# A change to a kernel

A Trainium2 kernel in raw Bass. Each change is traced through the code before it is run; then its result is given, and at the end why.

## The inputs

From the reference program:

~~~python
D_MODEL = 1024
BATCH = 1
SEQ = 1024
DEPTH = 1
MIX_WIDTH = D_MODEL
PLE_DIM = 256
DA_WIDTH = MIX_WIDTH // 2
DA_HEADS = 4
DA_V_DIM = DA_WIDTH // DA_HEADS
DA_HEAD_DIM = DA_V_DIM // 2
ROT_DIM = DA_HEAD_DIM // 4
ROPE_THETA = 500000.0
Q_BLOCK = 128
HG_WIDTH = MIX_WIDTH - DA_WIDTH
HG_HEADS = 4
HG_KEY_DIM = HG_WIDTH // HG_HEADS
HG_VAL_DIM = HG_WIDTH // HG_HEADS
CHUNK = 64
D_FF = 2816
CONV_WIDTH = 3
EPS = 1e-6
IN_SPLIT_SIZES = (
    DA_HEADS * 2 * DA_HEAD_DIM,
    DA_HEADS * 2 * DA_HEAD_DIM,
    DA_HEADS * DA_V_DIM,
    HG_HEADS * HG_KEY_DIM,
    HG_HEADS * HG_KEY_DIM,
    HG_HEADS * HG_KEY_DIM,
    HG_HEADS * HG_VAL_DIM,
    HG_HEADS * HG_VAL_DIM,
)
IN_COLS = sum(IN_SPLIT_SIZES)
IN_SPLIT_POINTS = tuple(int(c) for c in np.cumsum(IN_SPLIT_SIZES)[:-1])
HEAD_DIM = 64
CONV_HEADS = 4
ATTN_HEADS = 8
SGU_HEADS = 4
CONV_W = CONV_HEADS * HEAD_DIM
ATTN_W = ATTN_HEADS * HEAD_DIM
SGU_W = SGU_HEADS * HEAD_DIM
D_MIX = CONV_W + ATTN_W + SGU_W
def setup_inputs(seed=0):
    out = dict(first_inputs(seed))
    for name, value in second_inputs(seed + 1).items():
        if name != "x":
            out[name + "_2"] = value
    return out
def setup_inputs(seed=0):
    import zlib
    import numpy as np
    out = dict(_drawn_inputs(seed))
    spreads = {}
    factors = {'lam_q1': 64.0,
     'hg_lb_gamma': 3.104,
     'ffn_conv_b': 5.149,
     'norm_ple_g': 6.537,
     'q_norm_g_2': 5.144,
     'k_norm_g_2': 7.132,
     'sgu_norm_g_2': 6.376,
     'sgu_b_2': 4.696,
     'norm3_g_2': 36.358}
    for name, (base, spread) in spreads.items():
        noise = np.random.default_rng([zlib.crc32(name.encode()), seed]).standard_normal(out[name].shape)
        drawn = base * np.exp(spread * noise) if base else spread * noise
        out[name] = jnp.asarray(drawn.astype(out[name].dtype))
    for name, factor in factors.items():
        out[name] = (out[name] * factor).astype(out[name].dtype)
    return out
~~~

## The kernel

This version passes the check below. Parts that the changes do not touch are left out, as marked.

~~~python
import itertools
from contextlib import ExitStack
import numpy as np
import concourse.bass as bass
from concourse import mybir
F32 = mybir.dt.float32
F32R = mybir.dt.float32r
I32 = mybir.dt.int32
ALU = mybir.AluOpType
ACT = mybir.ActivationFunctionType
AX_X = mybir.AxisListType.X
P = 128
T = 1024
HALF = 512
KT = 8
# ... lines 16 to 24 left out
TWO_PI = 2.0 * np.pi
# ... lines 26 to 91 left out
class Plan:
    def __init__(self, turn, n_pairs, depths, prior, orders):
        self.turn, self.n_pairs = turn, n_pairs
        m0 = [sum(depths[:g]) for g in range(len(depths))]
        self.groups = [list(range(m, m + d)) for m, d in zip(m0, depths)]
# ... lines 97 to 108 left out
        self.index = {kind: n for n, kind in enumerate(self.kinds)}
        self.depth_of = {m: jj for ms in self.groups for jj, m in enumerate(ms)}
        self.group_of = {m: g for g, ms in enumerate(self.groups) for m in ms}
        self.slot = [[o for first, o in orders if n >= first][-1][n % 4] for n in range(self.entries)]
        self.before = [max([m for m in range(n) if self.slot[m] == self.slot[n]], default=None)
                       for n in range(self.entries)]
# ... lines 115 to 120 left out
        for g, ms in enumerate(self.groups):
# ... lines 122 to 152 left out
        for ms in self.groups:
            for jj, m in enumerate(ms):
# ... lines 155 to 185 left out
MAGIC = 1.5 * 2.0**23
_c2 = np.floor((TWO_PI - 6.28125) * 2.0**20) / 2.0**20
TURN = (6.28125, float(_c2), float(np.float32(TWO_PI - 6.28125 - _c2)))
# ... lines 189 to 235 left out
def bass_two_blocks(nc, io):
    ctx = ExitStack()
    with ctx:
        def at(name, cols, off, dt=F32, parts=P):
            shape = [parts, *cols] if isinstance(cols, tuple) else [parts, cols]
            return nc.alloc_sbuf_tensor_at(name, shape, dt, offset=SBUF_BASE + off)
        def sem(name):
            return ctx.enter_context(nc.semaphore(name))
        KB = 1024
# ... lines 245 to 259 left out
        CST = TMP + 8256 + 8192
        ident = at("ident", P, CST)
        cst = at("cst", 104, CST + 512)
# ... lines 263 to 270 left out
        one = cst[:, 0:1]
        invf = cst[:, 4:5]
        lower_rows, upper_rows = cst[:, 72:104], cst[:, 56:88]
        heads = (cst[:, 24:56], cst[:, 8:40])
        S0 = 64 * KB
        spread = at("spread", T, -15 * KB)
        spread_g = at("spread_g", T, (64 + 48) * KB)
        xpart = [at(f"part{k}", T, (16 + 4 * k if k < 4 else 32 + 4 * k) * KB) for k in range(KT)]
        ma_hi = [at(f"ma_hi{k}", T, o * KB, F32R) for k, o in enumerate((-15, -11, -7, 64))]
        ma_lo = [at(f"ma_lo{k}", T, (128 + 4 * k) * KB, F32R) for k in range(HEADS)]
        mg_hi = [at(f"mg_hi{k}", T, S0 + o * KB, F32R) for k, o in enumerate((8, 12, 36, 52))]
        mg_lo = [at(f"mg_lo{k}", T, S0 + o * KB, F32R) for k, o in enumerate((4, 32, 48, 24))]
# ... lines 283 to 290 left out
        dvt = at("dvt", (KT, P), S0 + 12 * KB)
        de0 = at("de0", (2, T), S0 + 16 * KB)
        de1 = at("de1", T, S0 + 24 * KB)
        dwt = at("dwt", (2, HALF), S0 + 32 * KB)
# ... lines 295 to 303 stand in the diff
        posi = at("posi", 64, S0 + 57 * KB, mybir.dt.int32)
        turn_ = [at("turn_sin", 64, S0 + 58 * KB), at("turn_cos", 64, S0 + 58 * KB + 256),
                 at("turn_neg", 64, S0 + 58 * KB + 512)]
        hq = [at("hq_even", T, S0), at("hq_odd", T, TMP)]
        hz = [[at("hzf_even", T, S0 + 4 * KB), at("hzb_even", T, S0 + 8 * KB)],
              [at("hzf_odd", T, TMP + 4 * KB), at("hzb_odd", T, TMP + 8256 + 4096)]]
        hv = at("hv", T, S0 + 12 * KB)
        hg = at("hg", T, S0 + 16 * KB)
        hvt = at("hvt", (KT, P), S0 + 20 * KB)
# ... lines 313 to 350 left out
        p_raw = [at(f"p_raw{k}", T, S0 + o * KB) for k, o in enumerate((32, 56))]
        e_hi = at("e_hi", (PT, T), S0 + 40 * KB, F32R)
        e_lo_ = [at(f"e_lo_{k}", T, S0 + o * KB, F32R) for k, o in enumerate((32, 56))]
# ... lines 354 to 358 left out
        class Operands:
            def __init__(self, name, places, squares, ring_at, stage_at, raw_at, sum_at):
                self.comb = [[at(f"{name}_comb{n}{j}", (4, HALF), pl[n] * KB, F32R) for n in range(2)]
                             for j, pl in enumerate(places)]
                self.stage = [at(f"{name}_stage{j}", (4, HALF), pl[1] * KB) for j, pl in enumerate(places)]
                self.lower = [[at(f"{name}_lower{n}{j}", T, pl[2 + n] * KB, F32R) for n in range(2)]
                              for j, pl in enumerate(places)]
                self.first = [[at(f"{name}_first{n}{j}", HALF, pl[4 + n] * KB, F32R) for n in range(2)]
                              for j, pl in enumerate(places)]
                self.square = [at(f"{name}_square{t}", T, squares[t] * KB) for t in range(2)]
                self.ring = [[at(f"{name}_ring{n}{r}", (3, HALF), o[n] * KB, F32R) for n in range(2)]
                             for r, o in enumerate(ring_at)]
                self.wait_ = [at(f"{name}_wait{r}", (3, HALF), o * KB) for r, o in enumerate(stage_at)]
                self.raw = [quarter] + [[at(f"{name}_raw{jj}{i}", HALF, o * KB)[:, :] for i, o in enumerate(os)]
                                        for jj, os in enumerate(raw_at)]
                self.sums = [asum, chunk] + [at(f"{name}_sum{jj}", HALF, o * KB) for jj, o in enumerate(sum_at)]
# ... lines 375 to 418 left out
        hidden = [nc.dram_tensor(f"hidden{ff.turn}", (ff.n_mids, P, 7, HALF), F32, kind="Internal").ap()
# ... lines 420 to 423 left out
        param_in = sem("param_in")
# ... lines 425 to 433 left out
        h_lo = sem("h_lo")
# ... lines 435 to 447 left out
        rstd_ready = sem("rstd_ready")
        dve_step = sem("dve_step")
        act_step = sem("act_step")
# ... lines 451 to 457 stand in the diff
        cs_out = sem("cs_out")
        cs_in = sem("cs_in")
        z_clear = sem("z_clear")
        z_in = sem("z_in")
        swap_dma = sem("swap_dma")
# ... lines 463 to 559 left out
        @block.sync
        def _(sp_):
            for k in range(KT):
                sp_.dma_start(x[:, k, :], io["x"][:, k, :]).then_inc(x_in[k], 16)
# ... lines 564 to 571 stand in the diff
                sp_.dma_start(w_raw[:, u % 2, :], io["w_mix"][u]).then_inc(w_in[u % 2], 16)
            for u in range(2, 5):
                load_mix(u)
            for n, order in enumerate((2, 0, 1)):
                sp_.wait_ge(cs_ready, n + 1)
                sp_.dma_start(rope[order].rearrange("f (b t) -> (f b) t", t=64), turn_[order][:, :]
# ... lines 578 to 587 left out
            def swap_rows(h, i):
# ... lines 589 to 596 left out
                for r in (0, 64):
                    sp_.dma_start(ang[r:r + 8, :], dq[h % 2][r + 8:r + 16, t, :]).then_inc(swap_dma, 16)
                    sp_.dma_start(ang[r + 8:r + 16, :], dq[h % 2][r:r + 8, t, :]).then_inc(swap_dma, 16)
# ... lines 600 to 605 left out
            def spread_factors(n):
                i = SPREAD.index(n)
                sp_.wait_ge(st_inv, n + 1)
                sp_.dma_start(factors[i], rsm[0:P:16, :]).then_inc(fac_out, 16)
                sp_.wait_ge(fac_out, 16 * (i + 1))
                sp_.wait_ge(mix_ready, i)
                if i >= HEADS:
# ... lines 613 to 618 stand in the diff
                swap_rows(h, 0)
                load_mix(U_DA + 3 * h + 4)
                if h > 1:
                    spread_factors(N_DA + h - 2)
# ... lines 623 to 627 left out
            def weights(name, u0, n, cols=(T, T), first=0, skip=0):
                src = io[name]
# ... lines 630 to 637 left out
            def load_quarter(ff, name, q, i):
# ... lines 639 to 653 left out
                sp_.dma_start(quarter[i], io[name][2 * q + i // 2, :, i % 2 * HALF:(i % 2 + 1) * HALF]
# ... lines 655 to 659 left out
            for k in range(2 * KT):
                u = U_OUT + k
                sp_.wait_ge(w_split, u - 1)
                sp_.dma_start(w_raw[:, u % 2, 0:HALF], io["w_out"][k]).then_inc(w_in[u % 2], 16)
# ... lines 664 to 667 left out
                if 1 <= k <= KT:
                    sp_.dma_start(xpart[k - 1][:, :], io["x"][:, KORD[k - 1], :]).then_inc(x_in[k - 1], 16)
# ... lines 670 to 672 left out
            def load_down(ff, of, name, m, i):
# ... lines 674 to 695 left out
                src = io[name][2 * m + i % 2, :, i // 2 * HALF:(i // 2 + 1) * HALF]
                done = quarter_in[i] if jj == 0 else raw_in[jj - 1][i]
                sp_.dma_start(of.raw[jj][i], src).then_inc(done, 16)
            def store_hidden(ff, m):
                sp_.wait_ge(hid_comb, ff.mid0 + m + 1)
                dst = hidden[ff.turn][m]
                sp_.dma_start(dst[:, 0:4, :], hcomb[:, :, :]).then_inc(hid_out, 16)
                sp_.dma_start(dst[:, 4, :], hbuf[:, 0, 0:HALF]).then_inc(hid_out, 16)
                sp_.dma_start(dst[:, 5:7, :].rearrange("p a b -> p (a b)"), hbuf[:, 1, :]).then_inc(hid_out, 16)
# ... lines 705 to 717 left out
            def load_emb(ff, name, v, h):
# ... lines 719 to 730 left out
                sp_.dma_start(quarter[2 + h], io[name][v, :, h * HALF:(h + 1) * HALF]
                              ).then_inc(quarter_in[2 + h], 16)
            def load_p(ff, name, k):
                sp_.wait_ge(f_full, ff.done(ff.n_pairs - 1, E_S1))
                sp_.dma_start(p_raw[k][:, :], io[name][:, k, :]).then_inc(p_in[k], 16)
            def feed_forward_weights(ff, of, first, second, p_name, emb_name, u0):
# ... lines 737 to 762 left out
                for g, ms in enumerate(ff.groups):
# ... lines 764 to 771 left out
                for u in range(u0, u0 + 2):
                    sp_.wait_ge(e_lo, (ff.emb_entry(1, 1) if u > u0 else ff.down_entry(ff.groups[-1][-1], E_S4)) + 1)
                    sp_.dma_start(w_raw[:, u % 2, :], io[emb_name][NE + u - u0]).then_inc(w_in[u % 2], 16)
            feed_forward_weights(FF1, of1, "w_gu", "w_dn", "p", "w_ple", U_PLE)
            weights("w_ple", U_PLE, KT, first=1, skip=NE)
            def spread_qk_factors(p):
# ... lines 778 to 781 left out
                for t in range(2):
                    for hh in range(2):
                        src = qk_factors[p - 1, :, 2 * t + hh, :].rearrange("(o r) c -> o r c", o=1)
                        sp_.dma_start(spread_qk[64 * hh:64 * hh + 64, t, :].rearrange("p (r c) -> p r c", r=4),
                                      src.to_broadcast([64, 4, T // 4])).then_inc(qk_fac_in, 16)
            for u in range(U_SB, U_OUT2):
# ... lines 788 to 791 left out
                sp_.dma_start(w_raw[:, u % 2, :], io["w_mix2"][u - U_SB]).then_inc(w_in[u % 2], 16)
# ... lines 793 to 797 left out
        def _(pool):
# ... lines 799 to 807 left out
            def split(u0, n, cols=(T, T)):
                def one_unit(u, s, turn, high_there, calm=None):
                    if not high_there:
# ... lines 811 to 814 left out
                        nc.gpsimd.tensor_tensor(w_hi[:, s, 0:cols[s]], w_raw[:, s, 0:cols[s]],
                                                zero.to_broadcast([P, cols[s]]), ALU.add).then_inc(w_hi_done, 1)
# ... lines 817 to 828 left out
            def split_ahead(u):
# ... lines 830 to 832 left out
                nc.gpsimd.tensor_tensor(w_hi[:, s, :], w_raw[:, s, :], zero.to_broadcast([P, T]),
# ... lines 834 to 859 left out
            def feed_forward(ff, of, u0):
# ... lines 861 to 938 left out
                            for m in ms:
                                combine(m, sums_of)
                for h in range(2):
# ... lines 942 to 973 stand in the diff
            split(U_DA, 5)
            pool.wait_ge(w_split, U_OUT)
            split(U_OUT, KT, (HALF, HALF))
# ... lines 977 to 987 left out
        def _(pe):
# ... lines 989 to 1053 left out
            def head_sums(bank=7):
                for g, src in enumerate((c_buf, ss)):
# ... lines 1056 to 1059 left out
            def head_bcast(n):
                pe.wait_ge(st_inv, n + 1)
                for g, bank in enumerate((4, 2)):
                    for r in (0, 2, 1, 3):
                        rows_ = slice(64 * (r // 2), 64 * (r // 2) + 64)
                        for hh in range(2):
                            at_ = 32 * r + 16 * g + 8 * hh
                            last = mm(ps[64 * hh:64 * hh + 64, bank + r // 2, 256 * (r % 2):256 * (r % 2) + 256],
                                      ident[rows_, at_:at_ + 1].to_broadcast([64, 64]), hsm[rows_, :],
                                      start=True, stop=True)
                last.then_inc(st_bc, 1)
            def row_sums(*sources, first=0, more=False):
                for n, src in enumerate(sources):
                    ends = n + 1 == len(sources)
                    for half, ones in enumerate((lower_rows, upper_rows)):
# ... lines 1075 to 1088 left out
            def row_bcast(n, bank, src=rsm):
                pe.wait_ge(st_inv, n + 1)
                for c in (0, 4, 1, 5, 2, 6, 3, 7):
                    rows_ = slice(64 * (c // 4), 64 * (c // 4) + 64)
                    last = mm(ps[:, bank + c // 4, (c % 4) * P:(c % 4 + 1) * P],
                              ident[rows_, 16 * c:16 * c + 1].to_broadcast([64, P]), src[rows_, :],
# ... lines 1095 to 1128 left out
            def downward(ff, of, g, at_):
# ... lines 1130 to 1138 left out
                for jj, m in enumerate(ms):
# ... lines 1140 to 1225 left out
            def first_steps(u, k, free=None):
# ... lines 1227 to 1235 left out
                pe.wait_ge(h_lo, k + 1)
# ... lines 1237 to 1241 left out
            def third_step(hf, k):
                cols, w = slice(hf * HALF, hf * HALF + HALF), slice(k * P, (k + 1) * P)
                out = ps[:, (4, 7)[hf], :]
                mm(out, third_hi[:, w], a_hi[:, k, cols], start=(k == 0), stop=False)
                mm(out, third_hi[:, w], a_lo[:, k, cols], start=False, stop=False)
# ... lines 1247 to 1253 left out
            for k in range(1, KT):
                pe.wait_ge(h_lo, k + 1)
                for hf in range(2):
                    k_step(0, hf, k, 0, a_hi, a_lo, KT, hf)
                if k == 1:
# ... lines 1259 to 1265 stand in the diff
            pe.wait_ge(w_split, U_DA + 3)
            for k in range(2):
                third_step(0, k)
            row_bcast(N_MIX, 5)
# ... lines 1270 to 1274 left out
            mm(ps[:, 5, 0:2], one[0:64, :].to_broadcast([64, P]), der[0:64, DER["lamp"]:DER["lamp"] + 2],
# ... lines 1276 to 1351 left out
            for h in range(HEADS):
# ... lines 1353 to 1409 left out
                for c in range(KT):
# ... lines 1411 to 1416 left out
                    for n, (lhs, rhs) in enumerate(parts):
# ... lines 1418 to 1439 left out
            def embedding(n, q0, h0, u0, turn):
                if not turn:
                    pe.wait_ge(e_out, KT + 6)
                for at_, k in enumerate(KFIN):
                    pe.wait_ge(h_lo, h0 + at_ + 1)
# ... lines 1445 to 1470 left out
            def first_unit(k):
                pe.wait_ge(h_lo, H_1 + k + 1)
# ... lines 1473 to 1633 left out
        def _(dve):
            tt = nc.vector.tensor_tensor
            ts = nc.vector.tensor_scalar
            stt = nc.vector.scalar_tensor_tensor
            steps = [0]
            def step(ins):
                ins.then_inc(dve_step, 1)
                steps[0] += 1
                dve.wait_ge(dve_step, steps[0])
# ... lines 1643 to 1646 left out
            def leave(u, dst, first=0, bank=0):
                for hf in range(2):
                    dve.wait_ge(acc_full, half_no(u, hf))
                    tt(dst[:, first + hf * HALF:first + (hf + 1) * HALF], ps[:, bank + hf, :],
                       rstd[:, hf * HALF:(hf + 1) * HALF], ALU.mult).then_inc(acc_free, 1)
            def leave_half(u, hf, dst, bank=None):
                dve.wait_ge(acc_full, half_no(u, hf))
                tt(dst[:, hf * HALF:(hf + 1) * HALF], ps[:, hf if bank is None else bank, :], rstd[:, hf * HALF:(hf + 1) * HALF],
# ... lines 1655 to 1658 left out
            def prep(q, k, gain, xk, h):
                dve.wait_ge(h_hi, h + k + 1)
                stt(a_lo[:, k, :], xk, gain, a_hi[:, k, :].bitcast(F32), ALU.mult,
                    ALU.subtract).then_inc(h_lo, 1)
# ... lines 1663 to 1666 left out
            def head_mean(n, bank=7):
                dve.wait_ge(st_sum, n + 1)
                ts(hsm[:, :], ps[:, bank, 0:256], 1.0 / 64, EPS, ALU.mult, ALU.add).then_inc(st_var, 1)
# ... lines 1670 to 1675 left out
            def row_inverse(n, scale):
                dve.wait_ge(st_sum, n + 1)
                ts(rsm[:, :], ps[:, 7, 0:P], scale, EPS, ALU.mult, ALU.add).then_inc(st_var, 1)
                dve.wait_ge(st_root, n + 1)
                nc.vector.reciprocal(rsm[:, :], rsm[:, :]).then_inc(st_inv, 1)
            def da_guard(h):
                if h:
                    dve.wait_ge(st_sum, N_DA + h)
                sums = dsum[:, h % 2, 0, :].rearrange("p (c o) -> p c o", o=1).to_broadcast([P, KT, 16])
                stt(guard[:, :].rearrange("p (c r) -> p c r", c=KT), sums, P * EPS, sums, ALU.mult,
                    ALU.mult).then_inc(guarded, 1)
            def da_inverse(h):
                dve.wait_ge(st_sum, N_DA + h + 1)
                ts(rsm[:, :], ps[:, 7, 0:P], 1.0 / P, None, ALU.mult).then_inc(st_var, 1)
            def da_root(h):
# ... lines 1691 to 1700 stand in the diff
                step(ts(dcol("qn"), col("qn"), 0.125, None, ALU.mult))
                step(tt(dcol("lamp"), col("lam", 0), col("lam", 1), ALU.mult))
                tt(dcol("lamp", 1), col("lam", 2), col("lam", 3), ALU.mult).then_inc(lam_ready, 1)
                step(tt(dcol("lb", 0, 8), col("gamma0", 0, 8), col("gamma1", 0, 8), ALU.max))
                step(tt(dcol("g0", 0, 8), col("gamma0", 0, 8), dcol("lb", 0, 8), ALU.subtract))
                tt(dcol("g1", 0, 8), col("gamma1", 0, 8), dcol("lb", 0, 8), ALU.subtract).then_inc(g_ready, 1)
            def bounds():
# ... lines 1708 to 1711 left out
                step(ts(dcol("omlb", 0, 8), dcol("lb", 0, 8), -1.0, 1.0, ALU.mult, ALU.add))
                step(stt(dcol("neg_lam"), dcol("lame", 1), LAMBDA_INIT, dcol("lame", 0), ALU.subtract,
                         ALU.subtract))
            def first_low(k):
                dve.wait_ge(x_in[k], 16)
                dve.wait_ge(h_hi, k + 1)
                stt(a_lo[:, k, :], x[:, k, :], col("norm_mix", k), a_hi[:, k, :].bitcast(F32), ALU.mult,
                    ALU.subtract).then_inc(h_lo, 1)
# ... lines 1720 to 1724 left out
                    dve.wait_ge(ss_ready, k)
                    tt(ss[:, :], ss[:, :], sq[:, k % 2, 0:T], ALU.add).then_inc(ss_ready, 1)
            dve.wait_ge(vec_in, 16)
            first_low(0)
# ... lines 1729 to 1736 stand in the diff
                first_sum(k - 1)
            first_sum(KT - 1)
            row_inverse(N_MIX, 1.0 / T)
            products()
# ... lines 1741 to 1744 left out
            def row_max(h, qt, m):
# ... lines 1746 to 1750 left out
                ts(rows[:, m, 1:2], rows[:, m, 0:1], -0.125, None, ALU.mult).then_inc(max_ready, 1)
            def combine(h, qt):
# ... lines 1753 to 1756 left out
                step(stt(rows[:, r, 6:7], rows[:, r, 5:6], dcol("neg_lam"), dsum[:, h % 2, 0, qt:qt + 1],
                         ALU.mult, ALU.mult))
                stt(de0[:, r, :], de1[:, :], rows[:, r, 6:7], de0[:, r, :], ALU.mult,
# ... lines 1760 to 1764 left out
            def rotate_first(t):
                other = ang[0:80, :] if t else other_q[0:80, :]
                dve.wait_ge(swapped if t else swap_dma, 64)
# ... lines 1768 to 1770 left out
            def rotate(h, t, part):
                qk, other = dq[h % 2][0:80, t, :], ang[0:80, :]
                if part == 0:
                    dve.wait_ge(swap_dma, 64 * (2 * h + 1 - t))
                    step(tt(other, other, sinm[0:80, :], ALU.mult))
                elif part == 1:
# ... lines 1777 to 1780 left out
            def low(h, t, m):
# ... lines 1782 to 1784 left out
                ins = tt(dkl[h % 2][r, :] if t else dqs[h % 2][m][o, :], dq[h % 2][r, t, :], hi, ALU.subtract)
                if m:
                    ins.then_inc(qk_low, 1)
            def da_norm(h):
                dve.wait_ge(fac_in, 16 * (h + 1))
                stt(mix[:, h, :], mix[:, h, :], dcol("subln"), spread[:, :], ALU.mult,
# ... lines 1791 to 1803 left out
            for h in range(HEADS):
# ... lines 1805 to 1810 left out
                for qt in range(KT):
# ... lines 1812 to 1823 left out
                    if h + 1 < HEADS:
# ... lines 1825 to 1829 left out
                        elif qt == 4:
                            for part in range(3):
                                rotate(h + 1, 0, part)
# ... lines 1833 to 1845 left out
            def hg_norm(h, bank=None):
# ... lines 1847 to 1850 left out
                step(stt(mix[:, HEADS + h, :], mix[:, HEADS + h, :], col("hgn"),
# ... lines 1852 to 1867 left out
            for h in range(HEADS):
# ... lines 1869 to 1879 left out
                def decay_pairs(l):
                    src, first = decays(l)
                    dst, to = decays(l + 1)
                    n = T >> (l + 1)
                    step(tt(strided(dst, to, [n, 2], [1, n]), strided(src, first, [2 * n, 2], [2, n]),
# ... lines 1885 to 1890 left out
                for d in range(2):
                    j = HEADS * d + h
                    dve.wait_ge(sig_done, 4 * h + 2 * d + 2)
                    step(ts(hf_[:, d, :], hf_[:, d, :], dcol("omlb", j), dcol("lb", j), ALU.mult, ALU.add))
                    step(ts(hk[:, d, :], hk[:, d, :], dcol("omlb", j), None, ALU.mult))
                    if h:
                        dve.wait_ge(ho_mm, h)
                    ins = tt(hqd[:, 1 - d, :], hqh[:, :], hf_[:, d, :], ALU.mult)
                ins.then_inc(q_first, 1)
# ... lines 1900 to 1921 left out
                tt(chunks(hatt[:, :], P), banks(4).rearrange("p (n t) -> p n t", t=P),
                   ident[:, :].rearrange("p (o t) -> p o t", o=1).to_broadcast([P, KT, P]),
# ... lines 1924 to 1937 left out
                def put(l, g):
                    i = 15 * h + 1 + 2 * l + g
                    dve.wait_ge(att_put, i - 1 if l or g else i)
                    mask = hmask[:, l, :].rearrange("p (o t) -> p o t", o=1).to_broadcast([P, 4, P])
# ... lines 1942 to 1966 left out
                for d in range(2):
# ... lines 1968 to 1972 left out
                    for a, c in zip(order[:-1], order[1:]):
                        kv = ps[:, 4 + a // 4, (a % 4) * P:(a % 4 + 1) * P]
                        dst = hk[:, d, c * P:(c + 1) * P]
                        if a == order[0]:
                            ins = nc.vector.tensor_copy(dst, kv)
                        else:
                            ins = stt(dst, hk[:, d, a * P:(a + 1) * P],
                                      far[:, first + KT * d + a:first + KT * d + a + 1], kv, ALU.mult, ALU.add)
                        if c == order[-1]:
                            ins.then_inc(state_ready, 1)
                        else:
                            step(ins)
# ... lines 1985 to 2005 left out
            def staged(of, jj, gain, part=0):
# ... lines 2007 to 2010 left out
                if jj == KPAIR - 1:
                    scaled, t1 = last_first(of)
                    t0 = STAGES * (of is of2) + jj
                    if part < 2:
                        step(ts(scaled, a[:, HALF:T], gk, None, ALU.mult))
                        stt(t1, a[:, 0:HALF], gk, scaled, ALU.mult, ALU.subtract).then_inc(t_stage, 1)
                    if part == 1:
                        return
                    dve.wait_ge(t_stage, t0 + 1)
                    stt(t2, b[:, HALF:T], g4, t1, ALU.mult, ALU.add).then_inc(t_stage, 1)
                    stt(t3, b[:, HALF:T], g4, scaled, ALU.mult, ALU.subtract).then_inc(t_stage, 1)
                    dve.wait_ge(t_stage, t0 + 3)
                    stt(t4, b[:, 0:HALF], g4, t2, ALU.mult, ALU.subtract).then_inc(t_stage, 1)
                    return
                step(ts(t3, a[:, HALF:T], gk, None, ALU.mult))
                step(stt(t1, a[:, 0:HALF], gk, t3, ALU.mult, ALU.subtract))
                step(stt(t2, b[:, HALF:T], g4, t1, ALU.mult, ALU.add))
                step(stt(t3, b[:, HALF:T], g4, t3, ALU.mult, ALU.subtract))
                stt(t4, b[:, 0:HALF], g4, t2, ALU.mult, ALU.subtract).then_inc(t_stage, 1)
            def lows(of, which, jj, gain):
# ... lines 2031 to 2041 left out
                stt(of.first[jj][1][:, :], x[:, k, 0:HALF], col(gain, k), of.first[jj][0][:, :].bitcast(F32),
# ... lines 2043 to 2054 left out
            def lower_low(of, which, jj, gain):
                k4 = jj + KPAIR
                dve.wait_ge(t_hi, T_ALL * which + 3 * jj + 2)
                stt(of.lower[jj][1][:, :], x[:, k4, :], col(gain, k4), of.lower[jj][0][:, :].bitcast(F32),
# ... lines 2059 to 2067 left out
            def out_projection(u0, turn, of, gain):
                def scaled(k):
                    dve.wait_ge(x_in[k], 16 * turn)
                    step(stt(x[:, k, :], x[:, k, :], col("final", k), rstd[:, :], ALU.mult, ALU.mult))
# ... lines 2072 to 2094 left out
            def add_down(ff, g, at_):
                i = DORD[at_]
                for c in range(4):
                    n = ff.added(g, at_, c)
                    row, hf = {E_S1: (c + KPAIR, 1), E_A12: (c, 0), E_S4: (c, 1)}.get(i, (c + KPAIR, 0))
                    dst = x[:, row, hf * HALF:(hf + 1) * HALF]
# ... lines 2101 to 2104 left out
                    if ends:
                        tt(dst, dst, ps[:, ff.bank(g, at_, c), :], ALU.subtract).then_inc(x_add, 1)
                    else:
                        tt(dst, ps[:, ff.bank(g, at_, c), :], dst, ALU.add).then_inc(x_add, 1)
# ... lines 2109 to 2121 left out
            def downs(ff, of, h, gain):
                def low(k):
                    dve.wait_ge(h_hi, h + KFIN.index(k) + 1)
                    stt(a_lo[:, k, :], x[:, k, :], col(gain, k), a_hi[:, k, :].bitcast(F32), ALU.mult,
                        ALU.subtract).then_inc(h_lo, 1)
# ... lines 2127 to 2188 left out
            ts(rsm[:, :], ps[:, 7, 0:P], 1.0 / T, EPS, ALU.mult, ALU.add).then_inc(st_var, 1)
# ... lines 2190 to 2196 left out
            def gated_tile(q):
# ... lines 2198 to 2215 left out
                ins = tt(uv[:, 1, :], upper if q else uv[:, 1, :], rstd[:, HALF:T], ALU.mult)
                if q:
                    step(ins)
                else:
                    ins.then_inc(gated, 1)
                dve.wait_ge(tap_first, q + 1)
                step(stt(conv, gate, col("conv_w1", q), conv, ALU.mult, ALU.add))
                stt(conv, pad[:, 2:T + 2], col("conv_w2", q), conv, ALU.mult, ALU.add).then_inc(conv_done, 1)
# ... lines 2224 to 2239 left out
            def final_low(k):
                dve.wait_ge(h_hi, H_1 + k + 1)
                stt(a_lo[:, k, :], x[:, k, :], dcol("fin_n1", k), a_hi[:, k, :].bitcast(F32), ALU.mult,
                    ALU.subtract).then_inc(h_lo, 1)
# ... lines 2244 to 2247 left out
            def embedding(u0, turn, rs):
# ... lines 2249 to 2253 left out
                for k in range(KT):
# ... lines 2255 to 2262 left out
                    for hf in range(2):
                        c = slice(hf * HALF, (hf + 1) * HALF)
                        dve.wait_ge(pg_sig, 2 * (KT * turn + k) + hf + 1)
                        ins = tt(c_buf[:, c], emb[k][:, c], pad_a[:, 0, c], ALU.mult)
                        if hf == 0:
                            ins.then_inc(dve_step, 1)
                            steps[0] += 1
                        else:
                            step(ins)
# ... lines 2272 to 2279 left out
            fin, both = hsm[:, 0:P], hsm[:, P:2 * P]
            ts(fin, ps[:, 7, 0:P], 1.0 / T, EPS, ALU.mult, ALU.add).then_inc(st_var, 1)
# ... lines 2282 to 2284 left out
            step(stt(both, ps[:, 7, P:2 * P], 1.0 / T, fin, ALU.mult, ALU.mult))
            step(tt(both, both, fin, ALU.mult))
            ts(both, both, EPS, None, ALU.add).then_inc(st_var, 1)
            dve.wait_ge(st_root, N_1 + 1)
            step(nc.vector.reciprocal(both, both))
            tt(both, both, fin, ALU.mult).then_inc(st_inv, 1)
# ... lines 2291 to 2323 left out
            for t, gain in enumerate((dcol("qn"), col("kn"))):
                stt(sk[0][:, t, :], sk[0][:, t, :], gain, banks(4 - 2 * t), ALU.mult, ALU.mult).then_inc(qk2_ready, 1)
            leave_half(U_SB + 2, 1, sv[:, :])
            dve.wait_ge(x_out, 16 * KT)
            for p in range(HEADS):
# ... lines 2329 to 2334 left out
                for n in range(NSEG + 1):
# ... lines 2336 to 2345 left out
                    if p + 1 < HEADS and n == NSEG - 1:
                        dve.wait_ge(qk_fac_in, 64 * (p + 1))
                        for t, gain in enumerate((dcol("qn"), col("kn"))):
                            stt(sk[(p + 1) % 2][:, t, :], sk[(p + 1) % 2][:, t, :], gain, spread_qk[:, t, :],
                                ALU.mult, ALU.mult).then_inc(qk2_ready, 1)
                    evict(slots[2 * n] + slots[2 * n + 1], u_next, next_)
            def short_conv(j):
                dve.wait_ge(acc_free, half_no((U_CV1 if j else U_CV) + 2, 1))
                step(tt(cp[:, 2:T + 2], cc[:, 0, :], cc[:, 1, :], ALU.mult))
                step(ts(cc[:, 0, :], cp[:, 0:T], col("conv2_w0", j), None, ALU.mult))
                step(stt(cc[:, 0, :], cp[:, 1:T + 1], col("conv2_w1", j), cc[:, 0, :], ALU.mult, ALU.add))
                step(stt(cc[:, 0, :], cp[:, 2:T + 2], col("conv2_w2", j), cc[:, 0, :], ALU.mult, ALU.add))
                tt(mix[:, j, :], cc[:, 0, :], cc[:, 2, :], ALU.mult).then_inc(mix_ready, 1)
                dve.wait_ge(mix_ready, 2 * HEADS + j + 1)
            def gate_bias(j):
                dve.wait_ge(gs_mm, j + 1)
                for hh in range(2):
                    r = slice(64 * hh, 64 * hh + 64)
                    tt(chunks(mix[r, 6 + j, :], P), banks(4 + 2 * hh)[r, :].rearrange("p (n t) -> p n t", t=P),
                       gb[r, j, :].rearrange("p (o t) -> p o t", o=1).to_broadcast([64, KT, P]),
# ... lines 2366 to 2379 left out
            tt(gw[:, :, :], gw[:, :, :], gmask[:, :].rearrange("p (o t) -> p o t", o=1)
               .to_broadcast([P, 4, P]), ALU.mult).then_inc(gw_ready, 1)
            dve.wait_ge(st_bc, bc_no(N_SG))
            for j in range(2):
                stt(gv[:, j, :], gv[:, j, :], col("sgu_g", j), banks(4 - 2 * j), ALU.mult,
# ... lines 2385 to 2402 left out
            def squared_tiles(q):
# ... lines 2404 to 2415 left out
                stt(pad[:, 0:T], gate_row if q else pad[:, 0:T], 0.0, rstd[:, :], ALU.max, ALU.mult).then_inc(hid_ready, 1)
                dve.wait_ge(f_full, FF2.done(q, E_A12))
                stt(uv[:, 0, :], ps[:, bk[E_A12], :], 0.0, rstd[:, 0:HALF], ALU.max, ALU.mult).then_inc(f_read, 1)
# ... lines 2419 to 2421 left out
                stt(uv[:, 1, :], upper if q else uv[:, 1, :], 0.0, rstd[:, HALF:T], ALU.max, ALU.mult).then_inc(hid_ready, 1)
# ... lines 2423 to 2434 left out
        def _(act):
# ... lines 2436 to 2438 left out
            def step(ins):
                ins.then_inc(act_step, 1)
                steps[0] += 1
# ... lines 2442 to 2448 stand in the diff
                return der[:, DER[name] + j:DER[name] + j + n]
            def prep(q, k, gain, xk):
                av(a_hi[:, k, :], xk, ACT.Copy, scale=gain).then_inc(h_hi, 1)
# ... lines 2452 to 2463 left out
            def gammas():
                act.wait_ge(g_ready, 1)
                step(av(dcol("g0", 0, 8), dcol("g0", 0, 8), ACT.Exp))
                step(av(dcol("g1", 0, 8), dcol("g1", 0, 8), ACT.Exp))
# ... lines 2468 to 2474 stand in the diff
                av(turn_[n][:, :], turn_[n][:, :], ACT.Sin).then_inc(cs_ready, 1)
            def first_high(k):
                act.wait_ge(x_in[k], 16)
                av(a_hi[:, k, :], x[:, k, :], ACT.Copy, scale=col("norm_mix", k)).then_inc(h_hi, 1)
            def first_square(k):
                if k >= 2:
# ... lines 2481 to 2486 stand in the diff
            for k in range(2):
                first_high(k)
                act.wait_ge(w_in[k], 16)
                av(w_hi[:, k, :], w_raw[:, k, :], ACT.Copy).then_inc(w_hi_done, 1)
            def weights_high_first(u, dst):
                act.wait_ge(w_in[u % 2], 16 * (u // 2 + 1))
                if u > 2:
                    act.wait_ge(acc_full, half_no(u - (2 if u == 3 else 4), 1))
                av(dst, w_raw[:, u % 2, :], ACT.Copy).then_inc(w_hi_done, 1)
            first_high(2)
            first_square(0)
            first_square(1)
# ... lines 2499 to 2506 stand in the diff
            row_sqrt(N_MIX)
            weights_high_first(3, w_hi[:, 1, :])
            keep_rstd(N_MIX)
            weights_high_first(4, w_hi[:, 0, :])
            act.wait_ge(cs_clear, 4)
            act.wait_ge(acc_free, half_no(U_DA + 1, 1))
            for r in (0, 64):
                act.dma_start(other_q[r:r + 8, :], dq[0][r + 8:r + 16, 0, :]).then_inc(swap_dma, 16)
                act.dma_start(other_q[r + 8:r + 16, :], dq[0][r:r + 8, 0, :]).then_inc(swap_dma, 16)
# ... lines 2516 to 2587 left out
            act.dma_start(hmask[:, :, :], io["hmask"]).then_inc(hmask_in, 16)
# ... lines 2589 to 2648 left out
            def load_x(source):
                for k in range(KT):
                    act.wait_ge(f_lo, F_MIX2 + k + 1)
                    act.dma_start(x[:, k, :], source[:, k, :]).then_inc(x_in[k], 16)
# ... lines 2653 to 2674 left out
            def combined_high(of, which, jj):
# ... lines 2676 to 2679 left out
                for n, name in enumerate(("T1", "T2", "T3", "T4")):
# ... lines 2681 to 2691 left out
            def entry_high(ff, of, e):
# ... lines 2693 to 2706 left out
                else:
                    jj = ff.depth_of[q] if what == "down" else 0
                    part = {E_A11: 0, E_A12: 1, E_A22: 3}.get(i)
                    if part is not None:
                        act.wait_ge(quarter_in[part] if jj == 0 else raw_in[jj - 1][part],
                                    16 * ff.load_no[what, q, part])
                        src = of.raw[jj][part]
# ... lines 2714 to 2759 left out
            def feed_forward(ff, of, n_stat, first_part, second_part):
# ... lines 2761 to 2802 left out
                for g, ms in enumerate(ff.groups):
                    for at_, i in enumerate(DORD):
# ... lines 2805 to 2876 left out
            def embedding(u0, turn, n):
                row_sqrt(n)
                keep_rstd(n)
                for k in range(KT):
# ... lines 2881 to 2890 left out
                    if turn:
                        act.dma_start(io["out"][:, k, :], x[:, k, :]).then_inc(out_done, 16)
# ... lines 2893 to 2907 left out
            act.dma_start(past[:, :], io["past"]).then_inc(tri_in, 16)
            act.dma_start(ctri[:, :], io["ctri"]).then_inc(tri_in, 16)
# ... lines 2910 to 2973 left out
            act.dma_start(gw[:, :, :], io["gw"]).then_inc(gate_in, 16)
            act.dma_start(gb[:, :, :], io["gb"]).then_inc(gate_in, 16)
            act.dma_start(gmask[:, :], io["gmask"]).then_inc(gate_in, 16)
# ... lines 2977 to 3022 left out
def constants():
    f = np.float32
    ident = np.eye(P, dtype=f)
    cst = np.zeros((P, 104), f)
    cst[:, 0] = 1.0
    cst[:64, 1] = 1.0
    cst[64:, 2] = 1.0
    cst[:, 72:88] = 1.0
    cst[:64, 24:32] = 1.0
    cst[64:, 32:40] = 1.0
    half = 8
    freq = f(500000.0) ** (-np.arange(half, dtype=f) / f(half))
    cst[:, 4] = np.repeat(freq, P // half)
    s = np.arange(P)[:, None]
    t = np.arange(P)[None, :]
    past = np.zeros((P, T), f)
    past[:, T - P:] = t >= s
    mask = np.zeros((P, LEVELS, P), np.int32)
# ... lines 3041 to 3044 left out
def kernel(**inputs):
# ... lines 3046 to 3060 left out
    arrays["pos"] = np.tile(v["positions"].reshape(T // 64, 64), (8, 1))
# ... lines 3062 to 3105 left out
    io = {k: nc.dram_tensor(f"in_{k}", a.shape, mybir.dt.from_np(a.dtype), kind="ExternalInput").ap()
          for k, a in arrays.items()}
    io["out"] = nc.dram_tensor("out_x", (P, KT, T), F32, kind="ExternalOutput").ap()
# ... lines 3109 to 3112 left out
~~~

## The check

Each version is built for the chip and then run in the instruction-level simulator with its race detector on. The run must end, and the outputs must be finite and agree with the reference within bounds. A version can fail by a data race, a semaphore race, a deadlock, NaN or inf, wrong values, a read of memory that it has not written, or a refusal by the build. The simulator fills memory that was never written with NaN and refuses most reads of bytes that still belong to an earlier tile.

## Change 1, to the kernel above

~~~diff
--- before.py
+++ after.py
@@ -295,9 +295,9 @@
         cosm = at("cosm", T, S0 + 40 * KB)
         sinm = at("sinm", T, S0 + 44 * KB)
         ang = at("ang", T, S0 + 49 * KB)
-        ang2 = at("ang2", 64, S0 + 53 * KB)
-        ang0 = at("ang0", 64, S0 + 53 * KB + 256)
-        angt = at("angt", 64, S0 + 53 * KB + 512)
+        ang2 = at("ang2", (2, 64), S0 + 53 * KB)
+        ang0 = at("ang0", 64, S0 + 53 * KB + 512)
+        turn_pair = at("turn_pair", (2, 64), S0 + 58 * KB)
         third_hi = at("third_hi", T, S0 + 24 * KB, F32R)
         third_lo = at("third_lo", T, S0 + 32 * KB, F32R)
         other_q = dvt[:, :, :].rearrange("p c e -> p (c e)")
@@ -451,7 +451,6 @@
         x_done = sem("x_done")
         xf_ready = sem("xf_ready")
         pos_in = sem("pos_in")
-        pool_step = sem("pool_step")
         ang_ready = sem("ang_ready")
         cs_ready = sem("cs_ready")
         cs_clear = sem("cs_clear")
@@ -564,8 +563,6 @@
                 if k < 2:
                     sp_.dma_start(w_raw[:, k, :], io["w_mix"][k]).then_inc(w_in[k], 16)
                 elif k == 2:
-                    sp_.dma_start(posi[:, :], io["pos"]).then_inc(pos_in, 16)
-                    sp_.dma_start(cst[:, :], io["cst"]).then_inc(param_in, 16)
                     sp_.dma_start(ident[:, :], io["ident"]).then_inc(param_in, 16)
             def load_mix(u):
                 sp_.wait_ge(w_split, u - 1)
@@ -613,6 +610,7 @@
                     sp_.wait_ge(decayed, 14 * (i - HEADS + 1))
                 sp_.dma_start((spread_g if i >= HEADS else spread)[:, :], factors[i].rearrange("(o c) t -> o (c t)", o=1).to_broadcast([P, T])
                               ).then_inc(fac_in, 16)
+            sp_.wait_ge(swap_dma, 64)
             for u in range(5, 7):
                 load_mix(u)
             for h in range(1, HEADS):
@@ -942,32 +940,12 @@
                     low(ff, ff.emb_entry(1, h), quarter[2 + h])
                 unit_low(u0)
                 unit_low(u0 + 1)
-            pool_steps = [0]
-            def step(ins):
-                ins.then_inc(pool_step, 1)
-                pool_steps[0] += 1
-                pool.wait_ge(pool_step, pool_steps[0])
-            def table(n, off):
-                ts, tt = nc.gpsimd.tensor_scalar, nc.gpsimd.tensor_tensor
-                a, w, dst = ang0[:, :], ang2[:, :], turn_[n][:, :]
-                if n:
-                    pool.wait_ge(ang_ready, 2)
-                step(ts(w, a, float(np.float32(1.0 / TWO_PI)), off, ALU.mult, ALU.add))
-                step(ts(w, w, MAGIC, None, ALU.add))
-                step(ts(w, w, MAGIC, None, ALU.subtract))
-                for source, part in zip((a, dst, dst), TURN):
-                    step(ts(angt[:, :], w, part, None, ALU.mult))
-                    step(tt(dst, source, angt[:, :], ALU.subtract))
-                step(ts(dst, dst, float(off * TWO_PI), 3.1415925, ALU.add, ALU.min))
-                ts(dst, dst, -3.1415925, None, ALU.max).then_inc(ang_ready, 1)
             def first_low(u, hi, lo):
                 pool.wait_ge(w_hi_done, u + 1)
                 nc.gpsimd.tensor_tensor(lo, w_raw[:, u % 2, :], hi.bitcast(F32), ALU.subtract).then_inc(w_split, 1)
             pool.wait_ge(w_split, 1)
             first_low(1, w_hi[:, 1, :], w_lo[:, 1, :])
-            pool.wait_ge(ang_ready, 1)
-            table(0, 0.0)
-            table(1, 0.25)
+            pool.wait_ge(h_lo, KT)
             first_low(2, third_hi[:, :], third_lo[:, :])
             for u in (3, 4):
                 first_low(u, w_hi[:, u % 2, :], w_lo[:, u % 2, :])
@@ -1259,7 +1237,8 @@
                     first_steps(1, 0)
                 else:
                     second_step(k - 1)
-            pe.wait_ge(param_in, 32)
+            pe.wait_ge(param_in, 16)
+            pe.wait_ge(pos_in, 32)
             pe.wait_ge(ss_ready, KT)
             row_sums(ss)
             second_step(KT - 1)
@@ -1691,10 +1670,20 @@
                 dve.wait_ge(st_root, N_DA + h + 1)
                 nc.vector.reciprocal(rsm[:, :], rsm[:, :]).then_inc(st_inv, 1)
             def angles():
-                dve.wait_ge(pos_in, 16)
-                dve.wait_ge(param_in, 32)
-                step(nc.vector.tensor_copy(ang0[:, :], posi[:, :]))
-                ts(ang0[:, :], ang0[:, :], invf, None, ALU.mult).then_inc(ang_ready, 1)
+                dve.wait_ge(pos_in, 32)
+                a, w, dst = ang0[:, :], ang2[:, :, :], turn_pair[:, :, :]
+                step(nc.vector.tensor_copy(a, posi[:, :]))
+                step(ts(a, a, invf, None, ALU.mult))
+                for n, off in enumerate((0.0, 0.25)):
+                    ins = ts(ang2[:, n, :], a, float(np.float32(1.0 / TWO_PI)), off, ALU.mult, ALU.add)
+                step(ins)
+                step(ts(w, w, MAGIC, None, ALU.add))
+                step(ts(w, w, MAGIC, None, ALU.subtract))
+                both = a.rearrange("p (o t) -> p o t", o=1).to_broadcast([P, 2, 64])
+                for source, part in zip((both, dst, dst), TURN):
+                    step(stt(dst, w, -part, source, ALU.mult, ALU.add))
+                step(ts(turn_pair[:, 1, :], turn_pair[:, 1, :], float(0.25 * TWO_PI), None, ALU.add))
+                ts(dst, dst, 3.1415925, -3.1415925, ALU.min, ALU.max).then_inc(ang_ready, 1)
             def products():
                 step(tt(dcol("fin_n1", 0, 8), col("final", 0, 8), col("norm1", 0, 8), ALU.mult))
                 step(ts(dcol("subln"), col("subln"), 1.0 - LAMBDA_INIT, None, ALU.mult))
@@ -1729,8 +1718,8 @@
             dve.wait_ge(w_hi_done, 1)
             tt(w_lo[:, 0, :], w_raw[:, 0, :], w_hi[:, 0, :].bitcast(F32), ALU.subtract).then_inc(w_split, 1)
             first_low(1)
+            angles()
             first_low(2)
-            angles()
             first_sum(1)
             for k in range(3, KT):
                 first_low(k)
@@ -2442,7 +2431,7 @@
                 act.wait_ge(act_step, steps[0])
             def until(sem_, value):
                 act.wait_ge(sem_, value)
-                act.wait_ge(param_in, 32)
+                act.wait_ge(param_in, 16)
             def col(name, j=0, n=1):
                 return vec[:, VEC[name] + j:VEC[name] + j + n]
             def dcol(name, j=0, n=1):
@@ -2468,7 +2457,7 @@
                 act.wait_ge(lam_mm, 1)
                 av(dcol("lame", 0, 2), ps[:, 5, 0:2], ACT.Exp).then_inc(lam_exp, 1)
             def turns(n):
-                act.wait_ge(ang_ready, n + 2)
+                act.wait_ge(ang_ready, 1)
                 if n == 0:
                     av(turn_[2][:, :], turn_[0][:, :], ACT.Sin, scale=-1.0).then_inc(cs_ready, 1)
                     act.wait_ge(cs_ready, 1)
@@ -2481,6 +2470,8 @@
                     act.wait_ge(ss_ready, k - 1)
                 av(sq[:, k % 2, 0:T], x[:, k, :], ACT.Square).then_inc(sq_ready, 1)
             act.dma_start(vec[:, :], io["vec"]).then_inc(vec_in, 16)
+            act.dma_start(posi[:, :], io["pos"]).then_inc(pos_in, 16)
+            act.dma_start(cst[:, :], io["cst"]).then_inc(pos_in, 16)
             act.wait_ge(der_ready, 1)
             av(rows[:, 0, 15:16], der[:, DER["zero"]:DER["zero"] + 1], ACT.Copy)
             act.wait_ge(vec_in, 16)
@@ -2499,8 +2490,9 @@
             for k in range(3, KT):
                 first_high(k)
                 first_square(k - 1)
+                if k == KT - 2:
+                    weights_high_first(2, third_hi[:, :])
             first_square(KT - 1)
-            weights_high_first(2, third_hi[:, :])
             turns(0)
             turns(1)
             av(rows[:, 0, 14:15], der[:, DER["zero"]:DER["zero"] + 1], ACT.Sqrt)
~~~

### Trace

1. Hunks in diff order.
   - Layout: `ang2` becomes (2, 64) at S0+53 KB, `ang0` moves to +512, `angt` goes, and `turn_pair` (2, 64) is laid at S0+58 KB over `turn_sin` and `turn_cos`.
   - Semaphore `pool_step` goes.
   - SP: the `posi` and `cst` loads go; only `ident` increments `param_in`.
   - SP: `wait_ge(swap_dma, 64)` before `load_mix(5)`.
   - Pool: `step` and `table` go, the `ang_ready` wait goes, and `wait_ge(h_lo, KT)` comes.
   - PE: `param_in` 16 and `pos_in` 32.
   - DVE: `angles()` computes both tables and is called before `first_low(2)`.
   - ACT: `until` uses 16, `turns` waits `ang_ready` 1, the `posi` and `cst` loads arrive with `pos_in`, and `weights_high_first(2)` moves to k == 6.

2. Bytes of the layout. `ang` covers S0+49 to S0+53 KB. `ang2` is 2·64·4 = 512 bytes, from 53 KB to 53 KB+512; `ang0` is 256 bytes, to 53 KB+768. The old three tensors ended at 53 KB+768 too. `turn_pair` covers 58 KB to 58 KB+512: row 0 equals `turn_[0]`, row 1 equals `turn_[1]` (+256), and `turn_neg` at +512 is untouched. `posi` ends at 57 KB+256. The footprint does not grow and nothing overlaps.

3. Does every reader of `cst` and `posi` wait for them? ACT issues both DMAs, each adding 16 to `pos_in`, with no other increment printed. Both `angles` and PE wait for 32, the full count of both; the Trainium skill's DMA page says only the full count means that all data landed, and 32 is reachable only when both have finished. DVE uses `invf` after its wait; PE uses `one` and `lower_rows` after its own.

4. `param_in` now reaches only 16, from `ident`. The printed waits, PE's and `until`'s, both ask 16. DVE used to wait for `ident` in `angles` and no longer does. Could its later `ident` read in the `hatt` product race? `row_inverse(N_MIX, ...)` waits `st_sum`, which comes from `row_sums(ss)`, issued after PE's `param_in` wait; all later DVE work is ordered behind the load.

5. `angles` by hand. `a` = float(posi), step; `a *= invf`, step. Trip n=0 writes `ang2[:, 0, :]` with off 0.0 and no increment; n=1 writes `ang2[:, 1, :]` with 0.25, and `step(ins)` waits on that one. Is row 0 complete when `w` is read? The skill's PSUM page calls VectorE's queue strict FIFO, and its VectorE page reports stale reads measured between two consecutive ops with no semaphore between them. Here row 0's writer is followed by a whole instruction whose completion is waited for. The passing `low(h, t, m)` relies on the same order: only m=1 increments `qk_low`.

6. The values. `stt(dst, w, -part, source, mult, add)` gives source − w·part, as the two removed instructions did. The first trip reads `both`, `a` broadcast to [P, 2, 64], and writes all 128 columns of `turn_pair`, so the second and third trips read written bytes. Row 1 then gets +π/2; row 0 formerly got +0.0. The clamp by min 3.1415925 and max −3.1415925 matches. Each dependent instruction is stepped; the last increments `ang_ready` to 1. Operands are SBUF, all at partition 0, the scalars float immediates or `invf`, at most 3-D: legal for VectorE.

7. ACT's use. `turns(0)` waits `ang_ready` 1, writes `turn_[2]` from `turn_[0]`, waits `cs_ready` 1, then overwrites `turn_[0]` with its sine; `turns(1)` handles `turn_[1]`. Both rows are finished at the one increment. SP's `cs_ready` waits 1, 2, 3 see the order 2, 0, 1 as before.

8. Removed Pool waits. Pool formerly owned `ang2` and the turn tables, and its own waits on `pool_step` and `ang_ready` ordered its writes there. Is DVE's use now ordered before Pool's later work? `h_lo` reaches 8 only at `first_low(7)`, after `angles` in DVE order; Pool's wait for 8 covers it. Pool's `first_low(2)` also waits `w_hi_done` 3, so `third_hi` is written before it is read.

9. The early `weights_high_first(2, third_hi)`. At k=6 ACT has done `first_high(6)` and `first_square(5)`, then waits `w_in[0]` ≥ 32. The second load of slot 0 is `load_mix(2)`, behind `w_split` ≥ 1, which DVE gives after `w_lo[:, 0]`, long before. SP's x loads precede it and show no wait on later ACT work. Could Pool block it? Pool's first action needs only `w_split` 1 and `w_hi_done` 2. `first_high(7)` follows on ACT, then `first_low(7)` brings `h_lo` to 8, then Pool goes on: no cycle. `third_hi` was formerly written right after `first_square(7)` with no wait on DVE's `first_sum(7)`, so `sq` and `ss` cannot share its bytes, and the earlier write meets no live reader.

10. The new SP wait. `swap_dma` 64 comes from the four ACT-issued DMAs into `other_q`. ACT reaches them after `weights_high_first(4)`, which needs `w_in[0]` 48, that is `load_mix(4)`, which needs `w_split` 3 from Pool's `first_low(2)`. SP issues load 4, and the rope traffic that needs only `cs_ready`, before the wait. `acc_free` for unit `U_DA + 1` needs units 0 and 1, `rstd`, and PE's third steps behind `w_split` 3. None needs unit 5 or later. The producer of `cs_clear` is in lines left out.

11. Can other increments meet the 64? `swap_rows(1, 0)` is issued on SP after this wait, so only the four ACT DMAs count. DVE's `rotate_first(0)` waits the same 64, and `rotate(1, 1, 0)` waits 128, met only by the later set. The wait is unambiguous.

12. Weighing. No printed line leaves an unmet count, an unordered access or an unwritten read. Lines left out could hold another `param_in` or `ang_ready` wait, but none is visible. The riskiest new access is ACT's read of `turn_[1]` after one increment; it closes at the final `ts(dst, ...).then_inc(ang_ready, 1)`, which covers both rows. The riskiest new wait is SP's on `swap_dma`; it closes because load 4 is issued ahead of it. The forecast is a pass.

Verdict before the run: it passes the check (chance of passing: 86 in 100).

### Result

The version read memory that it had not written, or went out of bounds.

~~~text
RuntimeError: Attempt to read data for sbuf tensor turn_sin_125 (id: 82) accessed memory that's potentially conflicting with
  - turn_pair_121 (line 241, 
~~~

## Trying a fix

The message, cut after `line 241, `, refuses a read through `turn_sin_125` (id 82) because its bytes potentially conflict with `turn_pair_121`. Both start at S0 + 58 KB: `turn_pair` spans 512 bytes, `turn_sin` its first 256 and `turn_cos` the last 256. The new `angles()` writes only through `turn_pair`; after `ang_ready` 1, ACT's `turns(0)` reads `turn_[0][:, :]`, a separate allocation that never wrote those bytes. Equal addresses and the semaphore do not hand the bytes over. The added `turn_pair = at(...)` beside the kept `turn_` handles set it off. `turns(1)` would meet the same refusal on `turn_cos`. A repair must give writer and readers one tensor; making the first two `turn_` entries views of `turn_pair` serves ACT and SP in one line. `ang2` and `ang0` are written and read through their own handles.

~~~diff
--- before.py
+++ after.py
@@ -303,5 +303,5 @@
         other_q = dvt[:, :, :].rearrange("p c e -> p (c e)")
         posi = at("posi", 64, S0 + 57 * KB, mybir.dt.int32)
-        turn_ = [at("turn_sin", 64, S0 + 58 * KB), at("turn_cos", 64, S0 + 58 * KB + 256),
+        turn_ = [turn_pair[:, 0, :], turn_pair[:, 1, :],
                  at("turn_neg", 64, S0 + 58 * KB + 512)]
         hq = [at("hq_even", T, S0), at("hq_odd", T, TMP)]
~~~

ACT's sines and SP's copies into `rope` now use the tensor that `angles()` writes, at the same addresses, so the refusal should go for both rows. Views taken with an integer index and sliced again already occur, as in `hidden[ff.turn][m]`. No count or space total changes. The remaining risk is a fault hidden behind this one, likely in the moved loads, the earlier `third_hi` write or the SP wait on `swap_dma`; the trace found none there. Chance of passing: 85 in 100.

The patched version passed the check.

The run confirms that one tensor for writer and readers removes the refusal, and that no second fault showed behind it; the patched version was not run on a chip. The patch only quiets the check: addresses, instructions, counts and waits are those of the failing version. It gives up no part of the change. A single (3, 64) tensor sliced three ways, with `turn_neg` in it, should serve as well.

## Why change 1 failed

The deciding rule comes from the check's text, which refuses most reads of bytes that still belong to an earlier tile: the simulator keeps written bytes by tensor. In the kernel before the change, Pool's `table` wrote `turn_[n][:, :]`, the name that ACT read.

On a chip the same bytes would be read: the Trainium skill's SBUF page describes an operand as a start address with steps and counts, and `ang_ready` orders the read after the last write. By the printed code only the checker objects; not run on a chip.

The trace in hindsight. Step 2 saw the overlap and passed over it: "row 0 equals `turn_[0]`, row 1 equals `turn_[1]` (+256)", then "nothing overlaps". That is false on its own figures. Step 7 then treated `turn_[0]` as written because `turn_pair` was, and step 12 closed "the riskiest new access" on the increment of `ang_ready`, which orders time but gives no ownership. The assumption left unchecked was that equal addresses make equal tensors. After `table` goes, no printed line writes `turn_[0]` under its own name before ACT's `av(turn_[2][:, :], turn_[0][:, :], ACT.Sin, scale=-1.0)`; with the stated check, this showed the refusal. Step 12's claim that no printed line leaves an unwritten read is false for the same reason. The other half of step 2's sentence holds: the footprint gains no bytes. Step 5's DVE order holds: the patched version keeps those lines and passes.

To carry over. When a change writes a buffer through a new tensor laid over old ones, check that each later reader uses the writer's own tensor or a view of it: this simulator refuses most reads under one tensor's name of bytes last written under another's, even with right bytes and ordered semaphores.
